# A change to a kernel

A Trainium2 kernel in raw Bass. Each change is traced through the code before it is run; then its result is given, and at the end why.

## The inputs

From the reference program:

~~~python
D_MODEL = 1024
BATCH = 1
SEQ = 256
DEPTH = 1
MEM_LEN = 256
DA_HEADS = 8
DA_HEAD_DIM = 64
DA_QK = DA_HEADS * 2 * DA_HEAD_DIM
DA_V = DA_HEADS * 2 * DA_HEAD_DIM
Q_BLOCK = 128
SSD_EXPAND = 2
SSD_INNER = SSD_EXPAND * D_MODEL
SSD_HEAD_DIM = 64
SSD_HEADS = SSD_INNER // SSD_HEAD_DIM
SSD_GROUPS = 4
SSD_HEADS_PER_GROUP = SSD_HEADS // SSD_GROUPS
SSD_STATE = 128
SSD_CONV = 4
SSD_CHUNK = 128
SSD_CONV_DIM = SSD_INNER + 2 * SSD_GROUPS * SSD_STATE
XA_HEADS = 4
XA_HEAD_DIM = D_MODEL // XA_HEADS
D_FF = 2816
N_BRANCH = 2
IN_SIZES = (DA_QK, DA_QK, DA_V, SSD_INNER, SSD_CONV_DIM, SSD_HEADS, N_BRANCH * D_MODEL)
IN_WIDTH = DA_QK + DA_QK + DA_V + SSD_INNER + SSD_CONV_DIM + SSD_HEADS + N_BRANCH * D_MODEL
NORM_EPS = 1e-6
SUBLN_EPS = 1e-5
HY_WIDTH = 512
HY_ORDER = 2
SHORT_CONV = 3
FILTER_EMB = 33
FILTER_HIDDEN = 64
DECAY_TARGET = 1e-2
FAST_DECAY = 0.3
SLOW_DECAY = 1.5
MIN_DECAY = math.log(DECAY_TARGET) / SLOW_DECAY
MLA_HEADS = 8
QK_NOPE = 64
V_DIM = 64
def setup_inputs(seed=0):
    out = dict(first_inputs(seed))
    for name, value in second_inputs(seed + 1).items():
        if name != "x":
            out[name + "_2"] = value
    return out
def setup_inputs(seed=0):
    import zlib
    import numpy as np
    out = dict(_drawn_inputs(seed))
    spreads = {}
    factors = {'ffn1_pre_g': 3.074,
     'ffn1_post_g': 4.753,
     'mix_post_g': 4.131,
     'b_gate': 8.0,
     'da_lambda_q1': 8.0,
     'da_subln_g': 6.563,
     'ssd_conv_b': 4.035,
     'ssd_norm_g': 5.479,
     'xa_pre_g': 4.973,
     'xa_post_g': 4.904,
     'mem_norm_g': 3.29,
     'ffn2_pre_g': 7.162,
     'ffn2_post_g': 8.0,
     'g_norm_2': 8.0,
     'b_gate_2': 21.402,
     'b_short_2': 8.0,
     'b_f1_2': 8.0,
     'freq_1_2': 8.0,
     'b_f2_2': 8.0,
     'freq_2_2': 8.0,
     'hy_bias_2': 5.097,
     'g_cq_2': 64.0,
     'w_uq_2': 3.772,
     'g_ckv_2': 64.0,
     'g_qn_2': 64.0,
     'g_kn_2': 64.0}
    for name, (base, spread) in spreads.items():
        noise = np.random.default_rng([zlib.crc32(name.encode()), seed]).standard_normal(out[name].shape)
        drawn = base * np.exp(spread * noise) if base else spread * noise
        out[name] = __import__('jax').numpy.asarray(drawn.astype(out[name].dtype))
    for name, factor in factors.items():
        out[name] = (out[name] * factor).astype(out[name].dtype)
    return out
~~~

## The kernel

This version passes the check below. Parts that the changes do not touch are left out, as marked.

~~~python
import math
from contextlib import ExitStack
import numpy as np
import concourse.bass as bass
from concourse import mybir
F32 = mybir.dt.float32
F32R = mybir.dt.float32r
I32 = mybir.dt.int32
ALU = mybir.AluOpType
ACT = mybir.ActivationFunctionType
AX = mybir.AxisListType
P = 128
SEQ = 256
TOK = SEQ // P
D = 1024
KD = D // P
# ... lines 17 to 23 left out
SSD_HEADS = 32
# ... lines 25 to 37 left out
Q_LORA, KV_LORA = 384, 256
# ... lines 39 to 51 left out
W_IN2_AT = {"hy": 0, "z_hy": 1536, "cq": 2048, "ckv": 2432, "rope": 2688, "z_at": 2720, "gate": 3232}
def weight_blocks():
    out = []
    def add(stage, w, cols, kt=KD, row=0):
        out.append((stage, w, row, kt, cols))
# ... lines 57 to 62 left out
    def plain(stage, w, at, n, width=256, kt=KD):
        for i in range(n):
            add(stage, w, [(at + i * width, width)], kt)
    ffn(1)
    plain("xa_kv", "xa_w_kv", 0, 8)
    add("dt", "w_in", [(W_IN_AT["dt"], SSD_HEADS)])
    plain("xbc", "w_in", W_IN_AT["xbc"], 12)
    plain("qkv", "w_in", W_IN_AT["q"], 12)
    plain("z", "w_in", W_IN_AT["z"], 8)
    plain("gate", "w_in", W_IN_AT["gate"], 8)
    plain("ssd_out", "w_branch_ssd", 0, 8, 128, 16)
    plain("attn_out", "w_branch_attn", 0, 4)
    plain("mix_out", "w_mix_out", 0, 4)
    plain("xa_q", "xa_w_q", 0, 4)
    plain("xa_o", "xa_w_o", 0, 4)
    ffn(2)
    add("cq", "w_in_2", [(W_IN2_AT["cq"], 256)])
    add("ckv", "w_in_2", [(W_IN2_AT["ckv"], 256)])
    add("cq_rope", "w_in_2", [(W_IN2_AT["cq"] + 256, P), (W_IN2_AT["rope"], QK_ROPE)])
    plain("z_hy", "w_in_2", W_IN2_AT["z_hy"], 2)
    plain("z_at", "w_in_2", W_IN2_AT["z_at"], 2)
    add("uq", "w_uq_2", [(0, 512)], 3)
    add("uq", "w_uq_2", [(512, 256)], 3)
    add("ukv", "w_ukv_2", [(0, 1024)], 2)
    plain("hy", "w_in_2", W_IN2_AT["hy"], 4)
    plain("gate2", "w_in_2", W_IN2_AT["gate"], 2)
    plain("steps", "w_in_2", W_IN2_AT["hy"] + 4 * 256, 2)
    plain("steps", "w_in_2", W_IN2_AT["gate"] + 2 * 256, 6)
    plain("hy_out", "w_hy_out_2", 0, 2, 512, 4)
    plain("at_out", "w_attn_out_2", 0, 2, 512, 4)
    plain("out", "w_out_2", 0, 4)
    return out
def up_at(n, j):
    return FIRST[f"ffn{n}"] + (j if j < 2 else 2 + 3 * (j // 2 - 1) + 2 * (j % 2))
def down_at(n, c):
    return FIRST[f"ffn{n}"] + (3 * c + 3 if c < PAIRS - 1 else 3 * PAIRS - 1)
def hy_at(i):
    return FIRST["hy"] + i if i < 4 else FIRST["steps"] + i - 4
def gate_at(i):
    return FIRST["gate2"] + i if i < 2 else FIRST["steps"] + i
BLOCKS = weight_blocks()
NBLOCK = len(BLOCKS)
assert NBLOCK % RING == 0
FIRST = {}
for _n, _b in enumerate(BLOCKS):
    FIRST.setdefault(_b[0], _n)
COLS = {}
for _name, _len in [("ffn1_pre_g", 8), ("mix_pre_g", 8), ("xa_pre_g", 8), ("mem_norm_g", 8), ("ffn2_pre_g", 8),
                    ("g_norm_2", 8), ("b_gate", 16), ("da_subln_g", 1), ("ssd_conv_w", 96), ("ssd_conv_b", 24),
                    ("ssd_norm_g", 16), ("b_gate_2", 16), ("w_short_2", 36), ("b_short_2", 12), ("g_cq_2", 3),
                    ("g_ckv_2", 2)]:
    COLS[_name] = (sum(v[1] for v in COLS.values()), _len)
NCOLS = sum(v[1] for v in COLS.values())
ROWS = {}
for _name, _len in [("ssd_dt_bias", 32), ("ssd_A_log", 32), ("ssd_D", 32), ("da_lambda_q1", 64), ("da_lambda_k1", 64),
                    ("da_lambda_q2", 64), ("da_lambda_k2", 64), ("g_qn_2", QK_DIM), ("g_kn_2", QK_DIM)]:
    ROWS[_name] = (sum(v[1] for v in ROWS.values()), _len)
NROWS = sum(v[1] for v in ROWS.values())
X_READY = [3, 6, 9, 12]
POST_SSQ = [4, 9, 14, 18]
# ... lines 123 to 129 stand in the diff
    return ((0,), (1, 2), (3, 4), (5, 6), (7,)) if n in RAW else ((0, 1), (2, 3), (4, 5), (6, 7))
COLUMNS_AT = [sum(len(columns_of(m)) for m in range(1, n)) for n in range(7)]
BY_SCALAR, BY_VECTOR = (0, 2, 4), (1, 3)
FOLD_AT = (0, 1, 1 + P)
FOLD = ((2, 0), (1, 2))
MIXED = [slice(0, 2), slice(2, 4), slice(4, 6), slice(6, 7), slice(7, 8)]
Y_TURNS = [4, 5, 6, 7, 0, 1, 2, 3]
POST = ["ffn1_post_g", "mix_post_g", "xa_post_g", "ffn2_post_g"]
def shape_constants():
    i = np.arange(P)
    upper = (i[:, None] <= i[None, :]).astype(np.float32)
    strict = (i[:, None] > i[None, :]).astype(np.float32)
    causal = np.where(strict.T > 0, np.float32(-1e30), np.float32(0))
    mask = np.concatenate([causal, np.zeros((P, P), np.float32), causal], axis=1)
    square = np.concatenate([np.eye(P, dtype=np.float32), upper, strict, mask], axis=1)
    w = 2 * np.pi * (np.arange(SEQ) + 0.5) / (2 * SEQ)
    s = np.arange(SEQ)
    def tiles(m):
        return np.ascontiguousarray(m.reshape(-1, P, m.shape[1]).transpose(1, 0, 2).astype(np.float32))
    even, odd = s[0::2], s[1::2]
    low = w[0:P]
    ahead = np.concatenate([np.cos(even[:, None] * low), np.cos(odd[:, None] * low),
                            -np.sin(even[:, None] * low), -np.sin(odd[:, None] * low)], axis=1)
    back = np.concatenate([np.cos(low[:, None] * even), np.cos(low[:, None] * odd),
                           -np.sin(low[:, None] * even), -np.sin(low[:, None] * odd)], axis=1) / SEQ
    fold = ahead.copy()
    fold[0, 2 * P:3 * P] = -np.sin(SEQ * low)
    dft = np.concatenate([ahead, fold, back], axis=1).astype(np.float32)
    t = np.linspace(0.0, 1.0, SEQ, dtype=np.float32)[:, None]
    bands = (FILTER_EMB - 1) // 2
    f = np.linspace(1e-4, bands - 1, bands, dtype=np.float32)
    ang = np.float32(2.0 * np.pi / SEQ) * np.arange(SEQ, dtype=np.float32)[:, None] * f[None, :]
    emb = np.concatenate([t, np.cos(ang), -np.sin(ang)], axis=-1).astype(np.float32)
    deltas = np.abs(np.linspace(math.log(1e-2) / 1.5, math.log(1e-2) / 0.3, HY, dtype=np.float32))
    order = np.concatenate([s[-1:], odd, even])
    decay = np.exp(-t * deltas).astype(np.float32)
    decay = np.concatenate([decay[order[at:at + P]] for at in FOLD_AT], axis=1)
    inv = np.float32(10000.0) ** (-np.arange(0, QK_ROPE, 2, dtype=np.float32) / np.float32(QK_ROPE))
    rot = s.astype(np.float32)[:, None] * inv[None, :]
    rope = tiles(np.concatenate([np.cos(rot), np.sin(rot)], axis=1))
    return {"c_square": square, "c_dft": dft, "c_emb": np.ascontiguousarray(emb[order].T), "c_decay": decay, "c_rope": rope}
def program(nc, a, out):
    with ExitStack() as ctx:
        def sb(name, shape, dt=F32, scope=ctx):
            return scope.enter_context(nc.sbuf_tensor("sb_" + name, shape, dt))
        sems = {}
        def S(name):
            if name not in sems:
                sems[name] = ctx.enter_context(nc.semaphore("s_" + name))
            return sems[name]
        strict_r = sb("strict_r", [P, P], F32R)
        rstd = sb("rstd", [P, 16])
        m_ssq = sb("m_ssq", [P, TOK * MLA_HEADS])
        xr = sb("xr", [P, TOK])
        xa_r = sb("xa_r", [P, TOK])
        fcols = sb("fcols", [FILTER_HIDDEN, 4])
        sub_g = sb("sub_g", [P, 1])
        ssq = sb("ssq", [P, TOK])
        post_ssq = sb("post_ssq", [P, TOK, 4])
        post_sum = sb("post_sum", [P, TOK])
# ... lines 190 to 195 left out
        hT_hi = sb("hT_hi", [P, KD, SEQ], F32R)
        hT_lo = sb("hT_lo", [P, KD, SEQ], F32R)
# ... lines 198 to 210 left out
        def place(at, name, shape, dt=F32):
# ... lines 212 to 219 left out
        for n in (1, 2):
            ffn[n] = {
# ... lines 222 to 224 left out
                "hi": place(24 + LINE, f"ffn{n}_hi", [P, 2, SEQ], F32R),
                "lo": place(26 + LINE, f"ffn{n}_lo", [P, 2, SEQ], F32R),
# ... lines 227 to 304 left out
        gate2 = place(0, "gate2", [P, 16, SEQ])
# ... lines 306 to 314 left out
        ckv = place(35, "ckv", [P, TOK, KV_LORA])
# ... lines 316 to 324 left out
        at_lo = place(53, "at_lo", [P, HY_TILES, SEQ], F32R)
        m_p = place(57, "m_p", [P, 2, 2, SEQ])
        k_rope = place(61, "k_rope", [P, TOK, QK_ROPE])
        m_ropeT = place(61.25, "m_ropeT", [P, TOK, QK_ROPE])
        m_st = place(61.5, "m_st", [P, 2, 2])
        m_sum = place(61.5625, "m_sum", [P, TOK, MLA_HEADS])
        m_rec = place(61.625, "m_rec", [P, TOK, MLA_HEADS])
        m_rs = place(61.6875, "m_rs", [P, TOK * MLA_HEADS])
        at_tok = place(48, "at_tok", [P, TOK, 2, V_DIM])
        msq = place(72, "msq", [P, TOK, MLA_HEADS, QK_DIM])
        m_t = place(100, "m_t", [P, 4, TOK, MLA_HEADS, 16])
        mqT = place(62, "mqT", [QK_DIM, 2, MLA_HEADS, SEQ])
        dft_a = place(78, "dft_a", [P, 4, P])
        m_PT = place(82, "m_PT", [P, 2, SEQ])
        hy_re = place(32, "hy_re", [P, 2, HY])
        hy_im = place(100, "hy_im", [P, 2, HY])
        hy_hi = place(84, "hy_hi", [P, HY_TILES, SEQ], F32R)
        hy_lo = place(88, "hy_lo", [P, HY_TILES, SEQ], F32R)
        mg2 = place(92, "mg2", [P, KD, SEQ])
        mq_rows = mq[:].rearrange("p s t h d -> p s t (h d)")
        banks = [ctx.enter_context(nc.psum_tensor(f"bank{i}", [P, 512], F32)) for i in range(8)]
        block_done, w_hi_in, w_lo_in = S("block_done"), S("w_hi_in"), S("w_lo_in")
        w_landed = [S(f"w_landed{i}") for i in range(RING)]
        bank_full = [S(f"bank_full{i}") for i in range(8)]
        bank_read = [S(f"bank_read{i}") for i in range(8)]
        fills = {}
        used = [0] * 8
        filled = [0] * 8
        def full(eng, key, turn=0):
            bank, _, n, b = fills[key]
            if b is None:
                eng.wait_ge(bank_full[bank], n)
            else:
                eng.wait_ge(block_done, b + 1 + TURN * turn)
            return banks[bank]
        def read(ins, key):
            ins.then_inc(bank_read[fills[key][0]], 1)
        def wait_read(eng, key, turn=0):
            eng.wait_ge(bank_read[fills[key][0]], fills[key][1] + turn)
        block = ctx.enter_context(nc.Block())
        @block.tensor
        def _(pe):
            def claim(key, bank, b=None):
                if used[bank]:
                    pe.wait_ge(bank_read[bank], used[bank])
                used[bank] += 1
                if b is None:
                    filled[bank] += 1
                fills[key] = (bank, used[bank], filled[bank], b)
                return banks[bank]
            def claim_turns(keys, bank, b, turn):
                pe.wait_ge(bank_read[bank], used[bank] + turn)
                for i, key in enumerate(keys):
                    used[bank] += 1
                    fills[key] = (bank, used[bank], filled[bank], b + TURN * i)
                return banks[bank]
            def ends(ins, key):
                ins.then_inc(bank_full[fills[key][0]], 1)
            def product(o, a_hi, a_lo, b_hi, b_lo, first, last):
# ... lines 384 to 395 stand in the diff
                        between()
                    c = slice(at + i * P, at + (i + 1) * P)
# ... lines 398 to 403 stand in the diff
            def feature_block(key, b, tiles, a_hi, a_lo, kt=KD, width=256, bank=None, at=0, last=True, ready=None, between=None):
# ... lines 405 to 411 stand in the diff
                    ends(mm, key)
            def token_block(key, b, width, a_hi, a_lo, bank=None, ready=None):
                hi, lo = weights(b, KD, width)
                o = claim(key, b % 3 if bank is None else bank, b)
                for t in range(TOK):
                    c = slice(t * P, (t + 1) * P)
# ... lines 418 to 423 stand in the diff
            def token_pair(keys, b, a_hi, a_lo, ready, at=None):
# ... lines 425 to 432 stand in the diff
                                     k == 0, k == KD - 1)
                    mm.then_inc(block_done, 1)
            def last_block(key, b, a_hi, a_lo, at=None):
                hi, lo = weights(b, KD, 256)
                for t in range(TOK):
                    o = claim(f"{key}.{t}", at[t] if at else 7 if t else b % 3, b if t else None)
                    c = slice(t * P, (t + 1) * P)
                    for k in range(KD):
                        mm = product(o[:, 0:256], a_hi[:, k, c], a_lo[:, k, c], hi[:, k, :], lo[:, k, :], k == 0, k == KD - 1)
                    if t == 0:
                        ends(mm, f"{key}.{t}")
                mm.then_inc(block_done, 1)
            def turn(o, src):
                return pe.transpose(o, src, ident)
            def stay_warm(a, b, times):
                for _ in range(times):
                    pe.matmul(banks[7][:], a, b, start=True, stop=True)
            def raw_turn(n, landed):
                o = [claim(f"norm{n}.{i}", 3 + i) for i in range(5)]
                for t in range(TOK):
                    for i, group in enumerate(columns_of(n)):
                        for j, k in enumerate(group):
                            if k % 4 == 0:
                                landed(t, k // 4)
                            c = j * SEQ + t * P
                            mm = turn(o[i][:, c:c + P], x[:, t, k * P:(k + 1) * P])
                        if t:
                            ends(mm, f"norm{n}.{i}")
            def x_landed(t, half):
                if half == 0:
                    pe.wait_ge(S(f"x_in{t}"), 16)
            def x_added(i_post):
                def landed(t, half):
                    if t or half == 0:
                        pe.wait_ge(S("x_ready"), X_READY[i_post] - 2 + t + t * half)
                return landed
            def root_turn(n):
                pe.wait_ge(S("root"), n)
                o = claim(f"rb{n}", 3)
                for t in range(TOK):
                    mm = turn(o[:, t * P:(t + 1) * P], xr[:, t:t + 1].to_broadcast([P, P]))
                ends(mm, f"rb{n}")
            def norm_turn(n, src, turns, at=(3, 4, 5, 6)):
                pe.wait_ge(S("xn_ready"), 2 * turns)
                for kp in range(KD // 2):
                    o = claim(f"norm{n}.{kp}", at[kp])
                    for kk in range(2):
                        for t in range(TOK):
                            k = 2 * kp + kk
                            mm = turn(o[:, kk * SEQ + t * P:kk * SEQ + (t + 1) * P], src[:, t, k * P:(k + 1) * P])
                    ends(mm, f"norm{n}.{kp}")
            def norm_done(n):
                first = [group[0] for group in columns_of(n)]
                def ready(k):
                    if k in first:
                        wait_read(pe, f"norm{n}.{first.index(k)}")
                return ready
            def first_block():
                ready = norm_done(0)
                o = claim("up1.0", 0, 0)
                w = w_raw[0][:].rearrange("p (k c) -> p k c", k=KD)
                for i in range(2):
                    for k in range(KD):
                        if i == 0:
                            ready(k)
                            if k % (KD // FIRST_PARTS) == 0:
                                part = k // (KD // FIRST_PARTS)
                                pe.wait_ge(w_landed[0] if part == FIRST_PARTS - 1 else S(f"part_landed0.{part}"), 16)
                        mm = pe.matmul(o[:, i * SEQ:(i + 1) * SEQ], w[:, k, i * P:(i + 1) * P], hT[:, k, :],
                                       start=k == 0, stop=k == KD - 1)
                mm.then_inc(block_done, 1)
            def second_ready(k):
                if k == 0:
                    pe.wait_ge(S("x_lo"), 1)
                    pe.wait_ge(S("part_lo"), 1)
                elif k == KD // SECOND_PARTS:
                    pe.wait_ge(S("x_lo"), 2)
                    pe.wait_ge(w_lo_in, 1)
            def ffn_part(n, norm):
                f = ffn[n]
                def up_block(j, turn=None, between=None):
                    b = up_at(n, j)
                    if turn is None:
                        if b == 0:
                            first_block()
                            return
                        ready = second_ready if b == SPLIT_FROM else None if j else norm_done(norm)
                        feature_block(f"up{n}.{j}", b, 2, hT_hi, hT_lo, ready=ready, between=between)
# ... lines 521 to 527 stand in the diff
                    hi, lo = halves(b, 2, D)
                    for k in range(2):
                        pe.wait_ge(S("ffn_lo"), FF_TILES * (n - 1) + 2 * c + 1 + k + 2 * turn)
                        for i in range(4):
                            t, h = slice(i // 2 * P, (i // 2 + 1) * P), slice(i % 2 * 512, (i % 2 + 1) * 512)
                            first, last = c == 0 and k == 0, c == PAIRS - 1 and k == 1
                            if k == 0 or i < 3 or len(parts) == 1:
                                mm = product(o[i][:], f["hi"][:, k, t], f["lo"][:, k, t], hi[:, k, h], lo[:, k, h], first, last)
                            else:
                                for m, (a, w) in enumerate(((f["hi"], hi), (f["hi"], lo), (f["lo"], hi))):
                                    at = 0
                                    for width in parts if all_three or m == 2 else (512,):
                                        cut = slice(i % 2 * 512 + at, i % 2 * 512 + at + width)
                                        mm = pe.matmul(o[i][:, at:at + width], a[:, k, t], w[:, k, cut], start=False, stop=False)
                                        at += width
                            if c == PAIRS - 1 and k == 1 and i < 3:
                                ends(mm, f"down{n}.{i}")
                    mm.then_inc(block_done, 1)
                for j in range(3):
                    up_block(j, between=(lambda: root_turn(n)) if j == 1 else None)
                o = [claim(f"down{n}.{i}", 3 + i, down_at(n, PAIRS - 1) if i == 3 else None) for i in range(4)]
                down_block(0, 0, *LAST_DOWN[n][0])
                up_block(3)
                with pe.Fori(0, PAIR_TURNS) as turn:
                    up_block(4, turn)
                    down_block(1, turn, *LAST_DOWN[n][1])
                    up_block(5, turn)
                up_block(FF_TILES - 2)
                down_block(PAIRS - 2, 0, *LAST_DOWN[n][2])
                up_block(FF_TILES - 1)
                if n == 1:
                    norm_turn(1, mem_xn, 1, (7, 0, 2, 1))
                down_block(PAIRS - 1)
            pe.wait_ge(S("zeros"), 1)
            stay_warm(zeros[:, 0:P], zeros[:], 2)
            pe.wait_ge(S("ident_in"), 16)
            raw_turn(0, x_landed)
            ffn_part(1, 0)
            for i in range(8):
                if i < 4:
                    feature_block(f"kv{i}", FIRST["xa_kv"] + i, 2, mem_hi, mem_lo, ready=None if i else norm_done(1))
                else:
                    token_block(f"kv{i}", FIRST["xa_kv"] + i, 256, mem_hi, mem_lo)
                if i == 4:
                    norm_turn(2, mix_xn, 2)
            hi, lo = weights(FIRST["dt"], KD, SSD_HEADS)
            o, ready = claim("dt", FIRST["dt"] % 3, FIRST["dt"]), norm_done(2)
            for k in range(KD):
                ready(k)
                mm = product(o[0:SSD_HEADS, 0:SEQ], hi[:, k, :], lo[:, k, :], hT_hi[:, k, :], hT_lo[:, k, :],
                             k == 0, k == KD - 1)
            mm.then_inc(block_done, 1)
            def dt_turn():
                wait_read(pe, "dt")
                o = claim("dtT", 5)
                for t in range(TOK):
                    mm = pe.transpose(o[:, t * SSD_HEADS:(t + 1) * SSD_HEADS], ssd_dtF[:, t * P:(t + 1) * P],
                                      ident[0:SSD_HEADS, 0:SSD_HEADS])
                ends(mm, "dtT")
            xbc, qkv, zb, gb = FIRST["xbc"], FIRST["qkv"], FIRST["z"], FIRST["gate"]
# ... lines 588 to 597 left out
            for i in range(12):
                feature_block(f"xbc{i}", xbc + i, 2, hT_hi, hT_lo)
# ... lines 600 to 637 left out
            for i in range(12):
                if i < 8:
                    feature_block(f"qkv{i}", qkv + i, 2, hT_hi, hT_lo)
                else:
                    token_block(f"qkv{i}", qkv + i, 256, hT_hi, hT_lo)
# ... lines 643 to 645 left out
                        wait_read(pe, f"xT{j}")
                if 1 <= i <= 8:
                    ssd_unit(i - 1)
                if 2 <= i <= 9:
                    ssd_diag(i - 2)
            def da_scores(h):
                for j in range(2):
                    o = claim(f"das{h}.{j}", 3 + j)
                    r = slice(j * DA_DIM, (j + 1) * DA_DIM)
                    pe.matmul(o[:, 0:P], da_q[r, h, 0:P], da_k[r, h, 0:P], start=True, stop=True)
                    mm = pe.matmul(o[:, P:P + SEQ], da_q[r, h, P:SEQ], da_k[r, h, :], start=True, stop=True)
                    ends(mm, f"das{h}.{j}")
            def da_turn(h):
                pe.wait_ge(S("da_P"), 2 * h + 2)
                o = claim(f"daT{h}", 5)
                for j in range(3):
                    mm = turn(o[:, j * P:(j + 1) * P], da_P[:, j * P:(j + 1) * P])
                ends(mm, f"daT{h}")
            def da_out(h):
                wait_read(pe, f"daT{h}")
                o = claim(f"dao{h}", 6)
                e = slice(h * P, (h + 1) * P)
                pe.matmul(o[:, 0:P], da_PT[:, 0:P], da_v[:, 0, e], start=True, stop=True)
                pe.matmul(o[:, P:2 * P], da_PT[:, P:2 * P], da_v[:, 0, e], start=True, stop=False)
                ends(pe.matmul(o[:, P:2 * P], da_PT[:, 2 * P:3 * P], da_v[:, 1, e], start=False, stop=True), f"dao{h}")
            def y_turn(kp):
                o = claim(f"yT{kp}", (5, 6, 3, 4, 7, 5, 6, 7)[kp])
                for i in range(2):
                    for t in range(TOK):
                        k = 2 * kp + i
                        mm = turn(o[:, i * SEQ + t * P:i * SEQ + (t + 1) * P], ssd_y[:, t, k * P:(k + 1) * P])
                ends(mm, f"yT{kp}")
            for i in range(16):
                if i < 8:
                    token_block(f"z{i}", zb + i, 256, hT_hi, hT_lo)
                    if i == 0:
                        for j in range(12):
                            wait_read(pe, f"qkv{j}")
                else:
                    feature_block(f"gate{i - 8}", gb + i - 8, 2, hT_hi, hT_lo)
                if i >= 13:
                    if i == 13:
                        pe.wait_ge(S("ssd_yn"), 8)
                    y_turn(i - 9)
                if 2 <= i <= 12 and i % 2 == 0:
                    da_turn(i // 2 - 1)
                if i <= 10 and i % 2 == 0:
                    da_scores(i // 2)
                if 3 <= i <= 13 and i % 2:
                    da_out(i // 2 - 1)
            y_turn(7)
            y_turn(0)
            y_order = [*range(8, 16), *range(8)]
            def ssd_block(i):
                b = FIRST["ssd_out"] + i
                hi, lo = weights(b, 16, P)
                o = claim(f"ssd{i}", b % 3, b)
                for n, k in enumerate(y_order):
                    if i == 0 and n in (2, 4, 6):
                        y_turn(n // 2)
# ... lines 706 to 711 stand in the diff
                ssd_block(i)
                if i in (3, 4):
                    da_out(i + 3)
                if i in (2, 3):
                    da_turn(i + 4)
                if i in (0, 1):
                    da_scores(i + 6)
                if i == 6:
                    pe.wait_ge(S("da_on"), 2)
                    for hp in range(4):
                        o = claim(f"oT{hp}", 3 + hp)
                        for j in range(2):
                            for t in range(TOK):
                                mm = turn(o[:, j * SEQ + t * P:j * SEQ + (t + 1) * P], da_o[:, 2 * hp + j, t, :])
                        ends(mm, f"oT{hp}")
            for hp in range(4):
                wait_read(pe, f"oT{hp}")
            def filter_hidden(i):
                o = claim(f"hid{i}", 7)
                if i == 0:
                    pe.wait_ge(S("filter_in"), 3 * 16)
                    mm = pe.matmul(o[0:FILTER_HIDDEN, 0:SEQ + 1], w_f12[0:FILTER_EMB, 0, :], emb[:, :], start=True, stop=True)
                else:
                    pe.wait_ge(S("hid_sin"), 1)
                    mm = pe.matmul(o[0:FILTER_HIDDEN, 0:SEQ + 1], w_f12[:, 1, :], hid[:, 1, :], start=True, stop=True)
                ends(mm, f"hid{i}")
            def filter_taps(i, bank):
                t, c = divmod(i, 4)
                if i == 0:
                    pe.wait_ge(S("hid_sin"), 2)
                    pe.wait_ge(S("w_f3_in"), 16)
                o = claim(f"taps{i}", bank)
                at = FOLD_AT[FOLD[t][c % 2]]
                ends(pe.matmul(o[:], hid[:, 3, at:at + P], w_f3[:, c * HY:(c + 1) * HY], start=True, stop=True),
                     f"taps{i}")
            def filter_spectrum(n, at):
                if n == 0:
                    pe.wait_ge(S("folded"), 4)
                    pe.wait_ge(S("dft_f_in"), 16)
                for i in range(4):
                    o = claim(f"spec{n}.{i}", at[i])
                    src = kfil[:, i, 2 * n * HY:(2 * n + 1) * HY] if i < 2 else kdif[:, i - 2, n, :]
                    ends(pe.matmul(o[:], dft_f[:, i, :], src, start=True, stop=True), f"spec{n}.{i}")
            for i in range(4):
                b = FIRST["attn_out"] + i
                if i < 3:
                    feature_block(f"attn{i}", b, 2, o_hi, o_lo)
                else:
                    feature_block("attn3.0", b, 1, o_hi, o_lo, last=False)
                    feature_block("attn3.1", b, 1, o_hi, o_lo, bank=6, at=P)
                if i in (0, 2):
                    filter_hidden(i // 2)
            def mixed_ready(k):
                if k % 2 == 0 or k == 7:
                    pe.wait_ge(S("mixed_lo"), k // 2 + 1 + (k == 7))
            token_pair(("mix0", "mix1"), FIRST["mix_out"], mixed_hi, mixed_lo, mixed_ready)
            token_block("mix2", FIRST["mix_out"] + 2, 256, mixed_hi, mixed_lo)
            last_block("mix3", FIRST["mix_out"] + 3, mixed_hi, mixed_lo)
            xq = FIRST["xa_q"]
            for i in range(6):
# ... lines 772 to 801 left out
            for i in range(XA_HEADS):
                feature_block(f"xaq{i}", FIRST["xa_q"] + i, 2, hT_hi, hT_lo, ready=None if i else norm_done(3))
# ... lines 804 to 821 left out
            token_block("xo2", FIRST["xa_o"] + 2, 256, xa_hi, xa_lo)
# ... lines 823 to 828 left out
            token_block("cq0", FIRST["cq"], 256, sec_hi, sec_lo, ready=norm_done(5))
            token_block("ckv", FIRST["ckv"], 256, sec_hi, sec_lo)
            norm_turn(6, sec_xn, 3)
            token_block("cq1", FIRST["cq_rope"], P + QK_ROPE, sec_hi, sec_lo)
            for i in range(4):
                feature_block(f"zz{i}", FIRST["z_hy"] + i, 2, hT_hi, hT_lo, ready=None if i else norm_done(6))
                if i == 2:
                    pe.wait_ge(S("c_ready"), 4)
                    for k in range(5):
                        if k % 2 == 0:
                            o = claim(f"cT{k // 2}", 3 + k // 2)
                        for t in range(TOK):
                            src = cq[:, t, k * P:(k + 1) * P] if k < 3 else ckv[:, t, (k - 3) * P:(k - 2) * P]
# ... lines 842 to 846 left out
            def token_wide(key, b, kt, width, a_hi, a_lo, at):
                hi, lo = weights(b, kt, width)
                for t in range(TOK):
                    for h in range(0, width, 512):
                        n = min(512, width - h)
                        o = claim(f"{key}.{t}.{h}", at[t * (width // 512 or 1) + h // 512], b)
                        for k in range(kt):
                            mm = product(o[:, 0:n], a_hi[:, k, t * P:(t + 1) * P], a_lo[:, k, t * P:(t + 1) * P],
                                         hi[:, k, h:h + n], lo[:, k, h:h + n], k == 0, k == kt - 1)
                mm.then_inc(block_done, 1)
# ... lines 857 to 931 left out
            def wide_out(key, b, hi, lo, at, ready=None, between=None):
                feature_block(f"{key}.0", b, 2, hi, lo, HY_TILES, 512, bank=at[0], last=False, ready=ready)
                if between:
                    between()
                feature_block(f"{key}.1", b, 2, hi, lo, HY_TILES, 512, bank=at[1], at=256)
            for i in range(4):
                feature_block(f"hy{i}", hy_at(i), 2, hT_hi, hT_lo)
            hyena_turn(0)
            feature_block("gg0", gate_at(0), 2, hT_hi, hT_lo)
            head_turn(0)
            hyena_ahead(0, 0)
            feature_block("gg1", gate_at(1), 2, hT_hi, hT_lo)
# ... lines 944 to 946 left out
            for i in range(MLA_HEADS + 2):
                if i < 2:
                    feature_block(f"hy{4 + i}", hy_at(4 + i), 2, hT_hi, hT_lo)
                elif i < 8:
                    feature_block(f"gg{i}", gate_at(i), 2, hT_hi, hT_lo)
# ... lines 952 to 965 left out
                if i >= 8:
                    wide_out(f"hyo{i - 8}", FIRST["hy_out"] + i - 8, hy_hi, hy_lo, ((0, 1), (2, 6))[i - 8],
                             None if i == 9 else hy_ready,
                             between=(lambda: at_turn(3, 7)) if i == 9 else lambda: mla_turn(7))
# ... lines 970 to 984 left out
            token_pair(("out0", "out1"), FIRST["out"], hT_hi, hT_lo, fin_ready, at=(0, 1))
            token_block("out2", FIRST["out"] + 2, 256, hT_hi, hT_lo, bank=2)
            last_block("out3", FIRST["out"] + 3, hT_hi, hT_lo, (6, 7))
        @block.scalar
        def _(act):
            rounded = [SPLIT_FROM]
            def round_block(b, turn=0):
                act.wait_ge(w_landed[b % RING], 16 * (b // RING + 1 + turn))
                if b >= STAGES:
                    act.wait_ge(block_done, b - STAGES + 1 + TURN * turn)
# ... lines 995 to 1014 left out
            def norm_high(n, gain, hi):
                for i, group in enumerate(columns_of(n)):
                    o = full(act, f"norm{n}.{i}")
                    for j, k in enumerate(group):
                        ins = act.activation(hi[:, k, :], o[:, j * SEQ:(j + 1) * SEQ], ACT.Copy, scale=col(gain, k))
# ... lines 1020 to 1024 left out
            def ffn_part(n):
# ... lines 1026 to 1029 left out
                def high(j, turn=0):
                    if j >= 2:
                        act.wait_ge(block_done, down_at(n, j // 2 - 1) + 1 + TURN * turn)
                    wait_read(act, f"up{n}.{j}", turn)
                    act.activation(f["hi"][:, j % 2, :], f["act"][:, j % 2, :], ACT.Copy).then_inc(S("ffn_hi"), 1)
# ... lines 1035 to 1109 left out
            for side, groups in enumerate(((0, 1, 2), (3, 4))):
# ... lines 1111 to 1113 left out
                act.activation(hT_hi[:, k, :], hT[:, k, :], ACT.Copy).then_inc(S("x_hi"), 1)
# ... lines 1115 to 1121 left out
            for i in range(8):
# ... lines 1123 to 1131 left out
                if i == 4:
                    norm_high(2, "mix_pre_g", hT_hi)
# ... lines 1134 to 1219 left out
            def y_columns(k):
                return (hT_hi, hT_lo) if k < 8 else (y2_hi, y2_lo)
# ... lines 1222 to 1313 left out
            norm_high(3, "xa_pre_g", hT_hi)
# ... lines 1315 to 1357 left out
            norm_high(4, "ffn2_pre_g", hT_hi)
# ... lines 1359 to 1376 left out
            o = full(act, "ckv")
            read(token_scale(ckv, two(o)), "ckv")
            after(FIRST["ckv"])
            norm_high(6, "g_norm_2", hT_hi)
# ... lines 1381 to 1384 left out
            for t in range(TOK):
                if t == 0:
                    wait_read(act, "cq0")
                    wait_read(act, "ckv")
# ... lines 1389 to 1394 left out
                act.activation(c_junk[:, 0:KV_LORA], ckv[:, t, :], ACT.Square, accum_out=c_ssq[:, 1, t:t + 1])\
                    .then_inc(S("c_ssq"), 1)
            after(FIRST["cq_rope"])
            for i in range(4):
# ... lines 1399 to 1401 left out
                if i == 2:
                    for k in range(5):
# ... lines 1404 to 1406 left out
                        act.activation(dst, o[:, k % 2 * SEQ:(k % 2 + 1) * SEQ], ACT.Copy, scale=g).then_inc(S("c_hi"), 1)
# ... lines 1408 to 1467 left out
            def gate_rows(i):
                o = full(act, f"gg{i}")
                for c in range(2):
                    ins = act.activation(gate2[:, 2 * i + c, :], o[:, c * SEQ:(c + 1) * SEQ], ACT.Identity,
# ... lines 1472 to 1480 left out
            for i in range(MLA_HEADS + 2):
# ... lines 1482 to 1496 left out
                if i >= 8:
# ... lines 1498 to 1500 left out
                    act.activation(gate2[:, c, :], gate2[:, c, :], ACT.Sigmoid).then_inc(S("gate2"), 1)
# ... lines 1502 to 1513 left out
            for i in range(4):
                act.wait_ge(S("fin"), i + 1)
                act.activation(hT_hi[:, 2 * i:2 * i + 2, :], mg2[:, 2 * i:2 * i + 2, :], ACT.Copy).then_inc(S("fin_hi"), 1)
            after(NBLOCK - 1)
        @block.vector
        def _(dve):
# ... lines 1520 to 1546 left out
            def inverse_root(dst, sums, n, width, eps, eps_tile=None):
                v, h, q = (newton[:, i, 0:n] for i in range(3))
                if eps_tile is None:
                    link(ts(v, sums, 1.0 / width, eps, ALU.mult, ALU.add))
                else:
                    link(stt(v, sums, 1.0 / width, eps_tile, ALU.mult, ALU.add))
# ... lines 1553 to 1577 left out
            def norm_low(n, gain, hi, lo):
                for i, group in enumerate(columns_of(n)):
                    dve.wait_ge(S("norm_hi"), COLUMNS_AT[n] + i + 1)
                    o = banks[fills[f"norm{n}.{i}"][0]]
                    for j, k in enumerate(group):
                        ins = stt(lo[:, k, :], o[:, j * SEQ:(j + 1) * SEQ], col(gain, k), f32(hi[:, k, :]),
                                  ALU.mult, ALU.subtract)
                    read(ins, f"norm{n}.{i}")
            def ffn_part(n):
                f = ffn[n]
                done = FF_TILES * (n - 1)
                def hidden_tile(j, between, behind, turn=0):
                    o = full(dve, f"up{n}.{j}", turn)
# ... lines 1591 to 1594 left out
                    read(tt(f["act"][:, j % 2, :], o[:, SEQ:2 * SEQ], f["gate"][:, j % 2, :], ALU.mult), f"up{n}.{j}")
                    for b in between:
                        low_block(b, turn)
                    dve.wait_ge(S("ffn_hi"), done + j + 1 + 2 * turn)
                    tt(f["lo"][:, j % 2, :], f["act"][:, j % 2, :], f32(f["hi"][:, j % 2, :]), ALU.subtract)\
# ... lines 1600 to 1638 left out
            def residual(i_post, keys, y, last):
                inverse_root(rstd[:, 2:4], post_ssq[:, :, last], 2, D, EPS, post_sum[:])
                for key in keys:
# ... lines 1642 to 1673 left out
            for side in range(2):
                dve.wait_ge(S("x_hi"), side + 1)
                k = slice(4 * side, 4 * side + 4)
                tt(hT_lo[:, k, :], hT[:, k, :], f32(hT_hi[:, k, :]), ALU.subtract).then_inc(S("x_lo"), 1)
# ... lines 1678 to 1686 left out
            norm_low(2, "mix_pre_g", hT_hi, hT_lo)
# ... lines 1688 to 1820 left out
            def y_low(kp):
                dve.wait_ge(S("y_hi"), Y_TURNS.index(kp) + 1)
                o = banks[fills[f"yT{kp}"][0]]
                for i in range(2):
                    k = 2 * kp + i
                    hi, lo = (hT_hi, hT_lo) if k < 8 else (y2_hi, y2_lo)
                    ins = stt(lo[:, k % 8, :], o[:, i * SEQ:(i + 1) * SEQ], col("ssd_norm_g", k), f32(hi[:, k % 8, :]),
# ... lines 1828 to 1866 left out
            for i in range(8):
                o = full(dve, f"ssd{i}")
                g = mix_gate[:, 8 + i, :]
                read(tt(g, o[:, 0:SEQ], g, ALU.mult), f"ssd{i}")
# ... lines 1871 to 1886 left out
            for i in range(8):
                wait_read(dve, f"ssd{i}")
# ... lines 1889 to 1900 left out
            for i, c in enumerate(MIXED):
                key = f"attn{i}" if i < 3 else f"attn3.{i - 3}"
# ... lines 1903 to 1917 left out
            norm_low(3, "xa_pre_g", hT_hi, hT_lo)
# ... lines 1919 to 1979 left out
            norm_low(4, "ffn2_pre_g", hT_hi, hT_lo)
# ... lines 1981 to 1992 left out
            norm_low(6, "g_norm_2", hT_hi, hT_lo)
            low_after(FIRST["ckv"])
# ... lines 1995 to 1997 left out
            for t in range(TOK):
                ts(cq[:, t, :], cq[:, t, :], rstd[:, 4 + t:5 + t], None, ALU.mult).then_inc(S("c_ready"), 1)
                ts(ckv[:, t, :], ckv[:, t, :], rstd[:, 6 + t:7 + t], None, ALU.mult).then_inc(S("c_ready"), 1)
            low_after(FIRST["z_hy"] + 2)
            for k in range(5):
                dve.wait_ge(S("c_hi"), min(2 * (k // 2) + 2, 5))
                o = banks[fills[f"cT{k // 2}"][0]]
                hi, lo, g = (cq_hi[:, k, :], cq_lo[:, k, :], col("g_cq_2", k)) if k < 3 else \
                    (ckv_hi[:, k - 3, :], ckv_lo[:, k - 3, :], col("g_ckv_2", k - 3))
                ins = stt(lo, o[:, k % 2 * SEQ:(k % 2 + 1) * SEQ], g, f32(hi), ALU.mult, ALU.subtract)
# ... lines 2008 to 2122 left out
            def fin_low(i):
                dve.wait_ge(S("fin_hi"), i + 1)
                tt(hT_lo[:, 2 * i:2 * i + 2, :], mg2[:, 2 * i:2 * i + 2, :], f32(hT_hi[:, 2 * i:2 * i + 2, :]), ALU.subtract)\
                    .then_inc(S("fin_lo"), 1)
            def wide_gate(i, first):
                for p in range(2):
# ... lines 2129 to 2131 left out
                    m, g = mg2[:, k:k + 2, :], gate2[:, (0 if first else 8) + k:(0 if first else 8) + k + 2, :]
# ... lines 2133 to 2146 left out
            for i in range(MLA_HEADS + 2):
# ... lines 2148 to 2188 left out
                if i == 8:
                    at_scale(3)
                    dve.wait_ge(S("gate2"), 1)
# ... lines 2192 to 2195 left out
            dve.wait_ge(S("gate2"), 2)
# ... lines 2197 to 2214 left out
        def _(sp):
# ... lines 2216 to 2222 left out
            sp.wait_ge(block_done, 1)
# ... lines 2224 to 2243 left out
def kernel(**inputs):
# ... lines 2245 to 2249 left out
    for n, (_, w, first, kt, columns) in enumerate(BLOCKS):
        rows = given[w][0][first:first + kt * P].reshape(kt, P, -1).transpose(1, 0, 2)
        width = sum(c for _, c in columns)
        part = stream[n, :, 0:kt * width].reshape(P, kt, width)
        at = 0
# ... lines 2255 to 2276 left out
~~~

## The check

Each version is built for the chip and then run in the instruction-level simulator with its race detector on. The run must end, and the outputs must be finite and agree with the reference within bounds. A version can fail by a data race, a semaphore race, a deadlock, NaN or inf, wrong values, a read of memory that it has not written, or a refusal by the build. The simulator fills memory that was never written with NaN and refuses most reads of bytes that still belong to an earlier tile.

## Change 1, to the kernel above

~~~diff
--- before.py
+++ after.py
@@ -123,7 +123,11 @@
 FIRST_PARTS, SECOND_PARTS = 4, 2
 LINE = 64 / 1024
 LAST_DOWN = {1: (((256, 256), False), ((256, 256), True), ((384, 128), False)),
-             2: (((256, 256), True), ((256, 256), True), ((448, 64), False))}
+             2: (((256, 256), True), ((512,), False), ((448, 64), False))}
+MORE = 2
+WIDER = {"kv5": 2, "xbc1": 2, "xbc7": 2, "xbc10": 2, "qkv1": 2, "qkv7": 2, "qkv8": 2, "qkv9": 2, "qkv10": 2,
+         "gate0": 2, "gate2": 2, "gate4": 2, "gate6": 2, "ssd5": 2, "attn3.0": 2, "mix2": 1, "xaq1": 2, "xo2": 1, "up2.5": 2,
+         "ckv": 1, "zz3": 2, "hy4": 2, "gg6": 2, "gg7": 2, "hyo0.0": 2, "hyo1.0": 2, "out2": 1}
 SPLIT_FROM = 1
 RAW = (0, 3, 4, 5)
 def columns_of(n):
@@ -384,12 +388,19 @@
                 pe.matmul(o, a_hi, b_hi, start=first, stop=False)
                 pe.matmul(o, a_hi, b_lo, start=False, stop=False)
                 return pe.matmul(o, a_lo, b_hi, start=False, stop=last)
+            def first_half(key, o, k, stat_hi, stat_lo, move_hi, move_lo, kt, width=256):
+                more = [MORE if k == 0 and m < WIDER.get(key, 0) else 0 for m in range(2)]
+                def moving(m, n):
+                    return m[:].rearrange("p k c -> p (k c)")[:, k * width:k * width + n]
+                pe.matmul(o[:, 0:width + more[0]], stat_hi, moving(move_hi, width + more[0]), start=k == 0, stop=False)
+                pe.matmul(o[:, 0:width + more[1]], stat_hi, moving(move_lo, width + more[1]), start=False, stop=False)
+                return pe.matmul(o[:, 0:width], stat_lo, moving(move_hi, width), start=False, stop=k == kt - 1)
             def halves(b, kt, width):
                 return [w[b % STAGES][:, 0:kt * width].rearrange("p (k c) -> p k c", k=kt) for w in (w_hi, w_lo)]
             def weights(b, kt, width):
                 pe.wait_ge(w_lo_in, b + 1 - SPLIT_FROM)
                 return halves(b, kt, width)
-            def feature_products(o, b, tiles, a_hi, a_lo, kt=KD, width=256, at=0, ready=None, between=None):
+            def feature_products(o, b, tiles, a_hi, a_lo, kt=KD, width=256, at=0, ready=None, between=None, key=None):
                 hi, lo = halves(b, kt, width)
                 for i in range(tiles):
                     if between and i == 1:
@@ -398,6 +409,9 @@
                     for k in range(kt):
                         if ready and i == 0:
                             ready(k)
+                        if i == 0:
+                            mm = first_half(key, o, k, hi[:, k, c], lo[:, k, c], a_hi, a_lo, kt)
+                            continue
                         mm = product(o[:, i * SEQ:(i + 1) * SEQ], hi[:, k, c], lo[:, k, c],
                                      a_hi[:, k, :], a_lo[:, k, :], k == 0, k == kt - 1)
                 return mm
@@ -405,7 +419,7 @@
                 if b != SPLIT_FROM:
                     pe.wait_ge(w_lo_in, b + 1 - SPLIT_FROM)
                 o = claim(key, b % 3 if bank is None else bank, b if last else None)
-                mm = feature_products(o, b, tiles, a_hi, a_lo, kt, width, at, ready, between)
+                mm = feature_products(o, b, tiles, a_hi, a_lo, kt, width, at, ready, between, key)
                 if last:
                     mm.then_inc(block_done, 1)
                 else:
@@ -418,6 +432,9 @@
                     for k in range(KD):
                         if ready and t == 0:
                             ready(k)
+                        if t == 0:
+                            mm = first_half(key, o, k, a_hi[:, k, c], a_lo[:, k, c], hi, lo, KD, width)
+                            continue
                         mm = product(o[:, t * 256:t * 256 + width], a_hi[:, k, c], a_lo[:, k, c],
                                      hi[:, k, :], lo[:, k, :], k == 0, k == KD - 1)
                 mm.then_inc(block_done, 1)
@@ -425,8 +442,8 @@
                 both = [(weights(b + i, KD, 256), claim(keys[i], at[i] if at else (b + i) % 3, b + i)) for i in range(2)]
                 for k in range(KD):
                     ready(k)
-                    for (hi, lo), o in both:
-                        product(o[:, 0:256], a_hi[:, k, 0:P], a_lo[:, k, 0:P], hi[:, k, :], lo[:, k, :], k == 0, k == KD - 1)
+                    for key, ((hi, lo), o) in zip(keys, both):
+                        first_half(key, o, k, a_hi[:, k, 0:P], a_lo[:, k, 0:P], hi, lo, KD)
                 for (hi, lo), o in both:
                     for k in range(KD):
                         mm = product(o[:, 256:512], a_hi[:, k, P:SEQ], a_lo[:, k, P:SEQ], hi[:, k, :], lo[:, k, :],
@@ -521,7 +538,7 @@
                         return
                     pe.wait_ge(w_lo_in, b + 1 - SPLIT_FROM + TURN * turn)
                     o = claim_turns([f"up{n}.{j + 2 * i}" for i in range(PAIR_TURNS)], b % 3, b, turn)
-                    feature_products(o, b, 2, hT_hi, hT_lo).then_inc(block_done, 1)
+                    feature_products(o, b, 2, hT_hi, hT_lo, key=f"up{n}.{j}").then_inc(block_done, 1)
                 def down_block(c, turn=0, parts=(512,), all_three=False):
                     b = down_at(n, c)
                     pe.wait_ge(w_lo_in, b + 1 - SPLIT_FROM + TURN * turn)
@@ -706,6 +723,9 @@
                     if i == 0 and k % 2 == 0:
                         wait_read(pe, f"yT{k // 2}")
                     c_hi, c_lo = (hT_hi, hT_lo) if k < 8 else (y2_hi, y2_lo)
+                    if n == 0:
+                        first_half(f"ssd{i}", o, 0, hi[:, k, :], lo[:, k, :], c_hi, c_lo, 16)
+                        continue
                     mm = product(o[:, 0:SEQ], hi[:, k, :], lo[:, k, :], c_hi[:, k % 8, :], c_lo[:, k % 8, :], n == 0, n == 15)
                 mm.then_inc(block_done, 1)
             for i in range(8):
~~~

### Trace

1. Hunks in order.
- Constants: `LAST_DOWN[2][1]` goes from `((256, 256), True)` to `((512,), False)`; new `MORE = 2` and the table `WIDER` of block keys.
- New `first_half`: three matmuls on PE into `o[:, 0:width]`, of which the first one or two are 2 columns wider at `k == 0` for listed keys. The moving operand is a flattened view.
- `feature_products`: new `key`; tile `i == 0` goes through `first_half`. `feature_block` passes `key`.
- `token_block`: `t == 0` goes through `first_half`, with the weights moving.
- `token_pair`: the first half goes through `first_half`, keys zipped.
- `up_block` in the Fori passes `key=f"up{n}.{j}"`.
- `ssd_block`: `n == 0` goes through `first_half`.
No semaphore, buffer or allocation is added.

2. `LAST_DOWN[2][1]`. `down_block(1, turn, *LAST_DOWN[n][1])` now gets `parts=(512,)`, `all_three=False`. With `len(parts) == 1` the test `k == 0 or i < 3 or len(parts) == 1` is always true, so each i, i = 3 at k = 1 included, runs `product(o[i][:], ...)`. With c = 1, `first` is `c == 0 and k == 0` = False. `last` needs `c == PAIRS - 1`; the printed code follows with `down_block(PAIRS - 2, ...)` and `down_block(PAIRS - 1)`, so c = 1 is earlier and `last` is False. The split form accumulated the same three products over columns 0:256 and 256:512; the new form does it in 512 columns, one bank. `mm` is bound and `mm.then_inc(block_done, 1)` still fires once. Equal sums.

3. `first_half`, unlisted key. `more = [0, 0]`, moving is `m[:].rearrange("p k c -> p (k c)")[:, k*width : k*width+width]`, the same bytes as `m[:, k, :]` when m is `[P, kt, width]`. Flags: `start=k == 0`, False, then `stop=k == kt - 1`, as in `product(..., k == 0, k == kt - 1)`. Operand order hi·hi, hi·lo, lo·hi is kept. Identical to the old code.

4. Shapes under the rearrange. In feature blocks and `ssd_block` the moving tensors hT, mem, y2, at, o, hy are indexed `[:, k, :]` against a 256-column output; hT and hy are printed as `[P, KD, SEQ]` and `[P, HY_TILES, SEQ]`. In token blocks the moving tensor is `halves(...)`, a slice `[:, 0:kt*width]` viewed as "p k c"; k steps by width and c by 1, so merging is contiguous. For `cq1` width is 160 and `first_half(..., KD, width)` steps by 160. For `hyo0.0` the block's weight width is 512, but `first_half` is called with only kt, so its width is 256, matching SEQ in hy_hi. The declarations of `o_hi`, `mem_hi` and `y2_hi` are left out; their use as `[:, k, :]` with a 256-column result fits three dimensions.

5. Legality of 258 columns. The output is `o[:, 0:258]` in a bank of 512 fp32, below the one-bank limit of the Trainium skill's page PSUM — Partial Sum Buffer. At k = 0 the moving view ends at 258, inside the tensor for kt = 4, 8 or 16. Partition steps are unchanged. Legal.

6. Do the two extra columns corrupt the second half? First trip for `xbc1`: at k = 0 the bank's bits are cleared, columns 0:258 are overwritten, the second matmul adds over 0:258, and the third and all of k = 1..7 write 0:256. Columns 256 and 257 hold finite leftovers with their bits set. Then i = 1, k = 0 runs `product(o[:, 256:512], ..., True, ...)` with start set: it clears the bank's bits and overwrites 256:512, leftovers included. The clear also hits the first half's bits, but that accumulation is finished, and the same skill page says clearing leaves data. PE matmuls start and complete in program order. For token blocks t = 1 writes `o[:, 256:512]` likewise (`kv5`, `ckv`, `mix2`, `xo2`, `out2`, `qkv8`–`qkv10`). With count 1 only the hi·hi matmul is wide; the same overwrite follows.

7. Blocks without a second half. `attn3.0` has `tiles=1` and `ssd5` fills only `o[:, 0:SEQ]`. Columns 256:258 keep leftovers. The ssd reader takes `o[:, 0:SEQ]`, and attn3.0 carries only the 256 columns of mixed tile 6. The bank is claimed as a whole by `claim`, which waits `bank_read[bank] >= used[bank]`, so no engine is using those columns. A later claimant's group opens with start. Harmless.

8. `token_pair`. For `mix0`, `mix1`, `out0`, `out1`, no key is in `WIDER`. `for key, ((hi, lo), o) in zip(keys, both)` unpacks the tuple built above it. `ready(k)` still precedes each k. The later loop over the second half and its `then_inc` are unchanged.

9. `ssd_block`. y_order begins with 8, so at n = 0, k = 8 and c_hi is y2_hi; old moving was `c_hi[:, 0, :]`. The new call passes k = 0, so the view begins at column 0 of y2: the same bytes, `start` True, `stop` 0 == 15 False. `continue` comes after the waits and y_turn. n = 15 binds `mm` and closes. For ssd5 the extra columns are y2 tile 1 (k = 9); ssd0 already waited on the yT reads of every k, and y2 is not rewritten before these blocks finish. Ordered.

10. Are the extra moving columns written before the read? The widened matmul at k = 0 reads columns 0 and 1 of tile 1, earlier than `ready(1)` would allow. Listed keys by readiness: `xbc1`, `xbc7`, `xbc10`, `qkv1`, `qkv7` and the gates follow `dt`, which ran `norm_done(2)` over every k; `xaq1` follows `xaq0`; `zz3` follows `zz0` with `norm_done(6)`; `hy4`, `gg6`, `gg7` read the same hT. `up2.5` follows up2.0. `attn3.0` follows attn0–2, which read all k of o_hi. Token keys read weight columns after `w_lo_in` covers the block. In each, tile 1 is read again later in the same block, so any overwriter already waits past it; no new write-after-read.

11. The remaining key is `hyo0.0`: `wide_out(..., None if i == 9 else hy_ready, ...)` passes `hy_ready` for i = 8, and this is the only listed key with a `ready`. At k = 0 the call order is `hy_ready(0)`, then a read of `hy_hi[:, 0:258]` and `hy_lo[:, 0:258]` flattened, which reaches tile 1. If `hy_ready(0)` covers only tile 0, this is a race with a writer of hy tile 1. The body of `hy_ready` and the writers are left out. If tiles come in pairs it is covered, as the pairing in `mixed_ready` (`k % 2 == 0`) and in `norm_done(6)` would suggest. The printed lines show no fault, so this stays open. `hyo1.0` comes after and has every tile ready.

12. The Fori. `feature_products(o, b, 2, hT_hi, hT_lo, key=f"up{n}.{j}")` with j = 4 or 5: key `up2.5` is traced once, applying to every turn. Banks come from `claim_turns` and the wait `used[bank] + turn` is unchanged. At `SPLIT_FROM` the key `up1.1` is unlisted, and `second_ready` still runs before each k.

13. Weighing. Sums are unchanged, leftovers are overwritten by a start matmul or never read, no semaphore count moves and operands stay in bounds. The riskiest new access is `hyo0.0`'s read of the first two columns of hy tile 1 after `hy_ready(0)` alone; for every other listed key an earlier block's wait, or for the token keys the block's own `w_lo_in` wait, closes it. With no fault in the printed lines, the forecast is a pass, with a data race at `hyo0.0` as the main alternative.

Verdict before the run: it passes the check (chance of passing: 77 in 100).

### Result

The version failed with a data race.

~~~text
RaceCondition: Single-core race (core 0)
READ(sb_hy_lo) without proper synchronization with prior op WRITE(sb_hy_lo) which is DVE instruction #1077, but this READ is only synchronized with DVE instructions through #1076.
Prior Instruction I-10762 : DVE TensorTensor wait:S[s_hy_hi]>=2 out=[dt.float32r@sb_hy_lo_set+256:[[1024, 128], [1, 256]]] in=[dt.float32@sb_hyF_set+256:[[3072, 128], [1, 256]], dt.float32@sb_hy_hi_set+256:[[1024, 128], [1, 256]]] op=AluOpType.subtract  update:S[s_hy_lo]++1
Current Instruction I-6961 :  PE Matmult out=[dt.float32@bank0_set:[[512, 128], [1, 258]]] in=[dt.float32r@sb_hy_lo_set:[[1024, 128], [1, 258]], dt.float32r@sb_w_hi1_set:[[2048, 128], [1, 128]]] start_tensor_calc=False stop_tensor_calc=False tile_size=(128, 128) tile_position=(0, 0) 
~~~

## Trying a fix

Step 11 found this at `hyo0.0`: the PE read of `sb_hy_lo`, 258 columns, reaches tile 1, which DVE #1077 writes at +256; PE is synchronized only through #1076. The widened k = 0 read must wait for `ready(1)`; other listed keys pass no `ready`.

~~~diff
--- before.py
+++ after.py
@@ -410,4 +410,6 @@
                         if ready and i == 0:
                             ready(k)
+                            if k == 0 and key in WIDER:
+                                ready(1)
                         if i == 0:
                             mm = first_half(key, o, k, hi[:, k, c], lo[:, k, c], a_hi, a_lo, kt)
~~~

The old k = 1 matmuls read tile 1 of both halves after `ready(1)`, so the same call before k = 0 covers columns 256 and 257. Only k = 0 matmuls, which signal nothing, stood between the two waits, so no new deadlock is expected. `ready(1)` now runs twice for `hyo0.0`, harmless if `hy_ready`, which is left out, only waits. A later race at `hyo1.0` or `out2` could still show, but the printed order speaks against it. Chance of passing: 90 in 100.

The patched version passed the check.

The run confirms that `ready(1)` ahead of the k = 0 matmuls orders the widened read, and that calling it twice does no harm in the simulator; the patched version was not run on a chip. The patch cures the fault and keeps every entry of `WIDER`. It gives up the k = 0 matmuls' freedom to start before tile 1 is ready. That `hy_ready` only waits rested on left-out lines, as the forecast said.

## Why change 1 failed

The rule, from the message, is that a read needs an ordering with the last writer of each byte it takes. Before the change the matmuls of tile k read exactly 256 columns, `a_hi[:, k, :]` and `a_lo[:, k, :]`, right after `ready(k)`, so wait and read covered the same tile.

On a chip the early read is truly unordered, as the engines synchronise only through semaphores. By the printed code its stray values reach only columns 256 and 257 of bank 0. `hyo0.0` has two tiles, and its own i = 1, k = 0 matmul overwrites those columns with `start` set, so no harm to the output follows from the printed lines; this was not run.

The trace in hindsight. Step 11 found the exact place and left it open, but leaned on a guess that step 13 then weighed as a pass: "If tiles come in pairs it is covered, as the pairing in `mixed_ready` (`k % 2 == 0`) and in `norm_done(6)` would suggest." Pairing was borrowed from other waits. The body of `hy_ready` is left out, so the printed lines did not settle it; they showed only that `hyo0.0` was the only listed key with a `ready`, and that the widened read ran past the tile in that call's argument. The message settles it: DVE #1077 writes 256 columns of `sb_hy_lo` at +256, one tile, and PE had waited only through #1076.

Step 10 gave the right test for the other feature keys, an earlier block that has waited for all tiles; `hyo0.0` fails it. The patched version supplies the missing wait inside the block.

To carry over. When a read, here a matmul's moving operand, is widened past its tile, check that some wait ahead of it covers the writer of the added bytes too, above all where a `ready(k)` releases tiles one at a time.
